# Two transformer blocks with several attention layers and squared-ReLU MLPs

A Trainium2 kernel in Tile, and a series of changes to it. Each change is traced through the code, then its result is given.

The kernel streams weight blocks from HBM, splits each into a high and a low float32r part, and runs one main step per block. An fm step accumulates 24 matmuls of a [128, 256] output in a "lin" tile; a panel step accumulates in both "acc" tiles. Function plan attaches side work such as norms, attention and splits to the main steps: the first list of an entry goes into the middle of a step, the second behind it, sorted by age and rank. PSUM tiles come from three tags, "lin", "acc" and "misc", with two slots each, and "tmp" tiles in SBUF have three slots. Tile derives all waits from the order in which the code issues reads and writes, and a tile gets its slot at its first write.

## The inputs

The reference program's inputs, by name, type and shape:

~~~text
x: float32 [1, 256, 1024]
mem: float32 [1, 256, 1024]
norm_mix_g: float32 [1, 1024]
w_in: float32 [1, 1024, 8192]
conv_w: float32 [1, 3, 1024]
w_conv_out: float32 [1, 1024, 1024]
lambda_q1: float32 [1, 64]
lambda_k1: float32 [1, 64]
lambda_q2: float32 [1, 64]
lambda_k2: float32 [1, 64]
subln_g: float32 [1, 128]
w_attn_out: float32 [1, 1024, 1024]
w_mix_out: float32 [1, 1024, 1024]
rel_bias: float32 [32, 8]
norm_cross_g: float32 [1, 1024]
norm_mem_g: float32 [1, 1024]
w_cq: float32 [1, 1024, 1024]
w_ckv: float32 [1, 1024, 2048]
w_co: float32 [1, 1024, 1024]
norm_ffn_g: float32 [1, 1024]
w_pq: float32 [1, 1024, 2048]
sub_keys: float32 [1, 2, 8, 128, 128]
peer_u: float32 [1, 16384, 1024]
peer_v: float32 [1, 16384, 1024]
final_g: float32 [1024]
mem_2: float32 [1, 256, 1024]
norm_mix_2: float32 [2, 1024]
w_in_2: float32 [2, 1024, 1024]
pool_w_2: float32 [1, 4, 192, 192]
pool_scale_2: float32 [1, 768]
kv_norm_2: float32 [1024]
w_kv_2: float32 [1024, 512]
k_norm_2: float32 [64]
q_norm_2: float32 [1, 64]
sinks_2: float32 [1, 12]
mem_norm_2: float32 [2, 1024]
w_mem_kv_2: float32 [2, 1024, 512]
mem_q_norm_2: float32 [2, 64]
mem_k_norm_2: float32 [2, 64]
w_out_2: float32 [2, 1024, 1024]
norm_mlp_2: float32 [2, 1024]
w_up_2: float32 [2, 1024, 4096]
w_down_2: float32 [2, 4096, 1024]
~~~

## The kernel

This version passes the check below. Parts that the changes do not touch are left out, as marked.

~~~python
import math
from contextlib import ExitStack
import concourse.bass as bass
import concourse.tile as tile
from concourse import mybir
from concourse._compat import with_exitstack
F32 = mybir.dt.float32
F32R = mybir.dt.float32r
F16 = mybir.dt.float16
I32 = mybir.dt.int32
U32 = mybir.dt.uint32
AF = mybir.ActivationFunctionType
OP = mybir.AluOpType
AX = mybir.AxisListType
P = 128
T = 256
KC = 8
NEG = -1e30
OUT = (6, 7, 0, 1, 2, 3, 4, 5)
QSLOT = (0, 3, 1, 4, 2, 5, 6, 9, 7, 10, 8, 11)
PAIRS = ((0, 1), (2, 3), (4, 5), (6, 7))
EARLY, LATE = ((0, 1, 2, 3, 4, 5), (6, 7)), ((0, 1, 4, 5), (2, 3), (6, 7))
PARTS = ((0, 32), (32, 56), (56, 92), (92, 128))
N_FIRST = 64
GSCALE = 2.0 ** 15
_FIELDS = (
    ("g_mix", 8), ("one", 1), ("ident", 128), ("iota", 128), ("blk", 2),
    ("g_cross", 8), ("g_mem", 8), ("g_ffn", 8), ("g_final", 8),
    ("conv", 24), ("subln", 1), ("lamv", 256), ("pool_scale", 6), ("g_kv", 8),
# ... lines 30 to 32 left out
OFF = {}
# ... lines 34 to 37 left out
N_SMALL, N_FAST = _o, 8
def plan(main, units, new_first=False):
    n = max([len(main)] + [a + len(b) for a, b in units])
    rank = lambda f: f.rank
    out = []
    for i in range(n):
        now = sorted(((i - a, b) for a, b in units if 0 <= i - a < len(b)), key=lambda t: t[0])
        mid = sorted((f for k, b in (now if new_first else now[::-1]) for f in b[k][0]), key=rank)
        if i < len(main):
            main[i].mid += mid
            out.append(main[i])
        else:
            out += mid
        out += sorted((f for k, b in now for f in b[k][1]), key=rank)
    return out
def within(main, items, first=0, last=None):
    last = len(main) if last is None else last
    k, n = 0, last - first
    for i in range(n):
        want = (len(items) * (i + 1)) // n
        main[first + i].mid += items[k:want]
        k = want
    return main
@with_exitstack
def tile_two_blocks(ctx: ExitStack, tc: tile.TileContext, d: dict, outT: bass.AP):
    nc = tc.nc
    ctx.enter_context(tc.manual_schedule())
    sb = ctx.enter_context(tc.tile_pool(name="sb", bufs=1))
    pp = ctx.enter_context(tc.tile_pool(name="pp", bufs=1, space=bass.MemoryType.PSUM))
    V, S, TE = nc.vector, nc.scalar, nc.tensor
    hook = d.get("hook")
    if hook: V, S, TE = hook.wrap(V, 'DVE'), hook.wrap(S, 'Activation'), hook.wrap(TE, 'PE')
    WARM = 7
    R_L, R_O, R_S = 2, 1, -1
    WB, LB, RB = 3, 2, 3
    late = []
    def lin_ps(shape):
        return pp.tile(shape, F32, name="lin_ps", tag="lin", bufs=2)
    def acc_ps():
        return pp.tile([P, 2, 512], F32, name="acc_ps", tag="acc", bufs=2)
    def misc_ps(shape):
        return pp.tile(shape, F32, name="misc_ps", tag="misc", bufs=2)
    def tmp(n, tag="tmp", bufs=3, dt=F32):
        return sb.tile([P, n], dt, name=tag, tag=tag, bufs=bufs)
    def mul(out, a, b):
        V.tensor_tensor(out, a, b, op=OP.mult)
    def add(out, a, b):
        V.tensor_tensor(out, a, b, op=OP.add)
    def sub(out, a, b):
        V.tensor_tensor(out, a, b, op=OP.subtract)
    def stt(out, a, s, b, op0, op1):
        V.scalar_tensor_tensor(out, a, s, b, op0=op0, op1=op1)
    def acopy(out, a, scale=1.0):
        S.activation(out, a, AF.Copy, scale=scale)
    small = sb.tile([P, N_SMALL], F32, name="small")
    x = sb.tile([P, KC, T], F32, name="x")
    nc.scalar.dma_start(small[:, :N_FAST], d["small"][:, :N_FAST])
    nc.scalar.dma_start(small[:, N_FAST:], d["small"][:, N_FAST:])
    def C(name, i=0, n=None):
        a, b = OFF[name]
        return small[:, a + i:(b if n is None else a + i + n)]
    ident = C("ident")
    one = C("one")
    hA = [sb.tile([P, KC, T], F32R, name=f"hA{i}") for i in range(2)]
    acc = sb.tile([P, T], F32, name="acc")
    rbc = sb.tile([P, T], F32, name="rbc")
    def part(i, dt=F32):
        a, b = PARTS[i]
        return sb.tile([P, (b - a) * T], dt, name=f"part{i}", tag=f"part{i}", bufs=1)
    class Arena:
        def __init__(self, t):
            self.t, self.o = t, 0
# ... lines 110 to 118 left out
        def __init__(self, run, src=None):
            self.mid, self.hold, self.rank = [], 0, 0
            self.run, self.src, self.label = run, src, getattr(run, 'label', run.__qualname__.split('.<locals>.')[-2])
    def flush():
        while late:
            late.pop(0)()
# ... lines 125 to 129 left out
    def execute(steps, opening):
        lin = [s for s in steps if s.src is not None]
        state = {"load": 0, "hi": 0, "lo": 0}
        def upto(what, f, n):
            while state[what] < min(len(lin), n):
                f(lin[state[what]])
                state[what] += 1
        def load(s):
            s.raw = sb.tile([P, 1024], F32, name="raw", tag="raw", bufs=RB)
            nc.sync.dma_start(s.raw, s.src)
        def high(s):
            s.hi = sb.tile([P, 1024], F32R, name="whi", tag="whi", bufs=WB)
            acopy(s.hi, s.raw)
        def low(s):
            s.lo = sb.tile([P, 1024], F32R, name="wlo", tag="wlo", bufs=LB + 1)
            sub(s.lo, s.raw, s.hi)
# ... lines 146 to 161 left out
            def ahead(n):
                upto("hi", high, n + WB)
                upto("lo", low, n + LB)
                upto("load", load, n + LB + RB)
# ... lines 166 to 173 left out
    def fm(w, c, act, evac, order=EARLY):
        passes = []
        for n in range(len(order) + 1):
            passes += [(k, a, 0) for a in range(2) for ks in order[n:n + 1] for k in ks]
            passes += [(k, 0, 1) for ks in order[max(n - 1, 0):n] for k in ks]
        def run(hi, lo):
            ws = [v.rearrange("p (k n) -> p k n", k=KC) for v in (hi, lo)]
            ps = lin_ps([P, T])
            for n, (k, a, b) in enumerate(passes):
                TE.matmul(ps, ws[a][:, k], act[b][:, k], start=n == 0, stop=n == 3 * KC - 1)
            middle(step)
            evac(c, ps)
        run.label = 'fm:' + evac.__qualname__.split('.<locals>.')[-1 if 'lambda' not in evac.__qualname__ else -2] + str(c)
        step = Step(run, w[c])
        return step
    def tm(w, u, act, evac):
        st = {}
        def half(h):
            def run(hi, lo):
                wh = hi.rearrange("p (k n) -> p k n", k=4)
                wl = lo.rearrange("p (k n) -> p k n", k=4)
                if h == 0:
                    st["ps"] = lin_ps([P, 2, T])
                ps = st["ps"]
                for k in range(4):
                    for tt in range(2):
                        a0 = act[0][:, 4 * h + k, tt * P:(tt + 1) * P]
                        TE.matmul(ps[:, tt], a0, wh[:, k], start=h == 0 and k == 0 and tt == 0, stop=False,
                                  skip_group_check=True)
                        TE.matmul(ps[:, tt], a0, wl[:, k], start=False, stop=False, skip_group_check=True)
                for k in range(4):
                    for tt in range(2):
                        a1 = act[1][:, 4 * h + k, tt * P:(tt + 1) * P]
                        TE.matmul(ps[:, tt], a1, wh[:, k], start=False, stop=h == 1 and k == 3, skip_group_check=True)
                middle(out[h])
                if h == 1:
                    evac(u, ps)
            return run
        out = [Step(half(h), w[u, h]) for h in range(2)]
        return out
    def split(hi, lo, src):
        acopy(hi, src)
        late.append(lambda: sub(lo, src, hi))
    def gain_split(dst, c, src, g):
        acopy(dst[0][:, c], src, scale=g)
        late.append(lambda: stt(dst[1][:, c], src, g, dst[0][:, c], OP.mult, OP.subtract))
    def rsqrt(ms):
        return rsqrt_end(ms, *rsqrt_start(ms))
# ... lines 222 to 235 left out
    def spread_tokens(out, col):
        for tt in range(2):
            TE.transpose(out[:, tt * P:(tt + 1) * P], col(tt), ident)
    def token_sums(key, sq):
        ps = AT["sum", key] = misc_ps([P, 2])
        for tt in range(2):
            TE.matmul(ps[:, tt:tt + 1], sq[:, tt * P:(tt + 1) * P], one, start=True, stop=True)
    def add_square(c, src):
        t = acc if c == 0 else tmp(T, "t1k", 4)
        S.activation(t, src, AF.Square)
        if c:
            late.append(lambda: add(acc, acc, t))
    def fold(sq, n=1024):
        add(sq[:, :n], sq[:, :n], sq[:, n:2 * n])
    def token_scale(key, eps=1e-6):
# ... lines 251 to 253 left out
        R[key] = sb.tile([P, 2], F32, name="r_" + key)
        V.tensor_copy(R[key], y)
    def token_row(key, bc):
        ps = misc_ps([P, T])
        spread_tokens(ps, lambda tt: R[key][:, tt:tt + 1].to_broadcast([P, P]))
        acopy(bc, ps)
    def scaled(r, s, name):
        q = sb.tile([P, 2], F32, name=name)
        V.tensor_scalar(q, r, s, None, op0=OP.mult)
        return q
    steps = []
    R, AT = {}, {}
    def do(f, *a):
        def run():
            if hook: hook.label = f.__name__ + str([q for q in a if isinstance(q, (int, str))])
            f(*a)
        run.label = f.__name__
        return Step(run)
    def ranked(rank, f):
        f.rank = rank
        return f
    def scale_unit(key, sq, bc=None, also=()):
        last = [do(token_scale, key)] + list(also)
        return ([([], [do(token_sums, key, sq)]), (last, [])]
                + ([([], [do(token_row, key, bc)])] if bc is not None else []))
    def dump(name, f):
        if "dbg_" + name in d:
            steps.append(do(lambda: nc.sync.dma_start(d["dbg_" + name], f())))
# ... lines 282 to 305 left out
    def warm_up():
        V.memset(acc, 0.0)
        for _ in range(WARM):
            TE.matmul(lin_ps([P, T]), acc[:, :P], acc, start=True, stop=True)
    def load_x(c):
        nc.sync.dma_start(x[:, c:c + 2], d["xT"][:, c:c + 2])
    def start_norm(c):
        for c in (c, c + 1):
            gain_split(hA, c, x[:, c], C("g_mix", c, 1))
    def start_squares():
        for c in (0, 4):
            S.activation(sq_a[:, c * T:(c + 4) * T], x[:, c:c + 4], AF.Square)
    def start_scales():
# ... lines 319 to 328 left out
        nl = sb.tile([P, 1], F32, name="nlam")
# ... lines 330 to 332 left out
        sg = sb.tile([P, 1], F32, name="subg")
        V.tensor_scalar(sg, C("subln"), 1.0 - (0.8 - 0.6 * math.exp(0.0)), None, op0=OP.mult)
        R["subg"] = sg
    def mem_chunk(c):
        gain_split(r2, c, memx[:, c], C("g_mem", c, 1))
    def mem_square(n):
        S.activation(sq_m[:, 1024 * n:1024 * (n + 1)], memx[:, 4 * n:4 * n + 4], AF.Square)
    def ev_v(dst, rname):
        def f(u, ps):
            for tt in range(2):
                acopy(dst[:, tt, u * T:(u + 1) * T], ps[:, tt], scale=R[rname][:, tt:tt + 1])
        return f
    def ev_copy(dst):
        return lambda c, ps: acopy(dst[:, c], ps)
    def ev_k(dst, bc):
        return lambda c, ps: mul(dst[:, c], ps, bc())
    def ev_cc(c, ps):
        R["tcc"] = tmp(T, "t1k", 4)
        mul(R["tcc"], ps, r2bc)
# ... lines 352 to 359 left out
    def ev_cb(c, ps):
        y = tmp(T)
        mul(y, ps, R["cv"])
        split(r1[0][:, c], r1[1][:, c], y)
# ... lines 364 to 368 left out
    def ev_ga(c, ps):
        t = tmp(T)
        mul(t, ps, rbc)
        S.activation(tha[:, c], t, AF.Tanh, scale=0.5)
# ... lines 373 to 379 left out
    def at_exps(h):
        nb, sm = tmp(4, "nb", 4), tmp(4, "sm", 4)
        for qb, o in ((1, 0), (0, T)):
            nk, s = P * (qb + 1), s_bufs[qb]
# ... lines 384 to 400 left out
    def at_transpose(h):
        ps = misc_ps([P, 2, T])
        for qb in range(2):
            for kb in range(qb + 1):
                TE.transpose(ps[:, kb, qb * P:(qb + 1) * P], s_bufs[qb][:, 0, kb * P:(kb + 1) * P], ident)
        aT = aT_bufs[h % 2]
        acopy(aT[:, 0], ps[:, 0])
        acopy(aT[:, 1, P:], ps[:, 1, P:])
    ms_at = sb.tile([P, 16], F32, name="ms_at")
    def at_out(h):
        aT = aT_bufs[h % 2]
        ps = AT["o"] = misc_ps([P, T])
        TE.matmul(ps, vT[:, 0, h * P:(h + 1) * P], aT[:, 0], start=True, stop=False, skip_group_check=True)
        TE.matmul(ps[:, P:], vT[:, 1, h * P:(h + 1) * P], aT[:, 1, P:], start=False, stop=True,
                  skip_group_check=True)
    def at_square(h):
        V.tensor_copy(o_at[:, h], AT["o"])
        AT["sq"] = tmp(T, "t1k", 4)
        S.activation(AT["sq"], AT["o"], AF.Square)
    def at_sums(h):
        ps = AT["ss"] = misc_ps([P, 2])
        for tt in range(2):
            TE.matmul(ps[:, tt:tt + 1], AT["sq"][:, tt * P:(tt + 1) * P], one, start=True, stop=True)
    def at_mean(h):
        V.tensor_scalar(ms_at[:, 2 * h:2 * h + 2], AT["ss"], 1.0 / 128, 1e-5, op0=OP.mult, op1=OP.add)
    def at_scale():
        AT["r"] = rsqrt(ms_at)
    def at_row(h):
        ps = AT["row"] = misc_ps([P, T])
        spread_tokens(ps, lambda tt: AT["r"][:, 2 * h + tt:2 * h + tt + 1].to_broadcast([P, P]))
    def at_norm(h):
        y = tmp(T)
        stt(y, AT["row"], R["subg"], o_at[:, h], OP.mult, OP.mult)
        split(r2[0][:, h], r2[1][:, h], y)
    sv = [s for u in range(4) for s in tm(d["w_v"], u, hA, ev_v(vT, "mix"))]
    qk = []
    for c in range(KC):
        qk += [fm(d["w_q"], c, hA, ev_copy(qF), order=PAIRS), fm(d["w_k"], c, hA, ev_k(kF, lambda: rbc))]
    conv = []
    for c in range(KC):
        conv += [fm(d["w_cc"], c, hA, ev_cc), fm(d["w_cx"], c, hA, ev_cx), fm(d["w_cb"], c, hA, ev_cb)]
    gates = [fm(d["w_ga"], c, hA, ev_ga) for c in range(KC)] + [fm(d["w_gc"], c, hA, ev_gc) for c in range(KC)]
    ck = [fm(d["w_ck"], c, r2, ev_k(ckF, lambda: rbc)) for c in range(KC)]
    cv_ = [s for u in range(4) for s in tm(d["w_cv"], u, r2, ev_v(cvT, "mem"))]
    units = [(0, [([do(fold, sq_a)], []), ([do(fold, sq_a, 512), do(fold, sq_a, 256)], [])]),
             (2, scale_unit("mix", sq_a, rbc)), (5, [([do(start_scales)], [])]),
             (1, [([do(nc.sync.dma_start, bias, d["relb"])], [])]), (8, [([do(nc.sync.dma_start, memx, d["memT"])], [])]),
             (54, [([do(mem_square, 0), do(mem_square, 1)], []), ([do(fold, sq_m, 1024)], []),
                   ([do(fold, sq_m, 512)], []), ([do(fold, sq_m, 256)], [])]),
             (58, scale_unit("mem", sq_m))]
    for h in range(8):
        units += [(10 + 6 * h, [([], [do(at_logits, h)]), ([do(at_exps, h)], []), ([do(at_probs, h)], []),
                               ([], [do(at_transpose, h)]), ([], [do(at_out, h)]), ([do(at_square, h)], []),
                               ([], [do(at_sums, h)]), ([do(at_mean, h)], [])])]
    units += [(62, [([do(at_scale)], [])])]
    units += [(63, [([do(at_norm, h - 1)] if h else [], [do(at_row, h)] if h < KC else []) for h in range(KC + 1)])]
    def ev_convout(c, ps):
        mul(m1[:, c], ps, thc[:, c])
    def ev_attnout(c, ps):
        t = tmp(T)
        stt(t, tha[:, c], 1.0, ps, OP.add, OP.mult)
        add(t, t, m1[:, c])
        split(r1[0][:, c], r1[1][:, c], t)
    def ev_mix(c, ps):
        stt(x[:, c], ps, 0.5, x[:, c], OP.mult, OP.add)
        gain_split(hA, c, x[:, c], C("g_cross", c, 1))
        add_square(c, x[:, c])
    convout = [fm(d["w_conv_out"], c, r1, ev_convout) for c in range(KC)]
    attnout = [fm(d["w_attn_out"], c, r2, ev_attnout) for c in range(KC)]
    mixout = [fm(d["w_mix_out"], c, r1, ev_mix) for c in range(KC)]
    units += [(66, [([], [do(token_row, "mem", rbc)])])]
    steps += plan(qk[0:3:2] + sv + qk[1:4:2] + qk[4:] + conv + gates + convout, units)
    dump("qF", lambda: qF)
    dump("kF", lambda: kF)
# ... lines 475 to 477 left out
    dump("o_at", lambda: o_at)
    steps += attnout
    steps += plan(mixout, [(0, [([do(mem_chunk, c)], []) for c in range(KC)])])
    dump("x1", lambda: x)
    dump("x1", lambda: x)
    def cross_scales():
        R["rx16"] = scaled(R["cross"], 1.0 / 16, "r_cross16")
    def softmax_rows(ps, scales, nb_scale, e):
        nb, sm = tmp(2, "nb", 4), tmp(2, "sm", 4)
        V.tensor_reduce(nb, ps[:, :, :T], axis=AX.X, op=OP.max, negate=True)
        mul(nb, nb, nb_scale)
        for i in range(2):
            S.activation(e[:, i], ps[:, i, :T], AF.Exp, bias=nb[:, i:i + 1], scale=scales[i],
                         accum_out=sm[:, i:i + 1])
        return sm
    def divide_rows(e, sm):
        V.reciprocal(sm, sm)
        for i in range(2):
            V.tensor_scalar(e[:, i], e[:, i], sm[:, i:i + 1], None, op0=OP.mult)
    def cr_logits(h):
        ps = AT["l"] = acc_ps()
        for tt in range(2):
            for k in range(2):
                TE.matmul(ps[:, tt, :T], qF[:, 2 * h + k, tt * P:(tt + 1) * P], ckF[:, 2 * h + k],
                          start=k == 0, stop=k == 1)
    def cr_exps(h):
        AT["cr", h] = softmax_rows(AT["l"], [R["rx16"][:, tt:tt + 1] for tt in range(2)], R["rx16"], e_bufs[h % 2])
    def cr_probs(h):
        divide_rows(e_bufs[h % 2], AT["cr", h])
    def cr_turn(h):
        tr_pair(e_bufs[h % 2], aT_bufs[h % 2])
    def tr_pair(e, dst):
        ps = acc_ps()[:, 0].rearrange("p (m t) -> p m t", m=2)
        for tt in range(2):
            for m in range(2):
                TE.transpose(ps[:, m, tt * P:(tt + 1) * P], e[:, tt, m * P:(m + 1) * P], ident)
        acopy(dst, ps)
    def cr_out(h):
# ... lines 516 to 520 left out
    def cr_split(h):
        for j in range(2):
            split(r1[0][:, 2 * h + j], r1[1][:, 2 * h + j], AT["o", j])
# ... lines 524 to 531 left out
    def ev_co(c, ps):
        add(x[:, c], ps, x[:, c])
        gain_split(r2, c, x[:, c], C("g_ffn", c, 1))
        add_square(c, x[:, c])
# ... lines 536 to 554 left out
    iota4 = sb.tile([P, P, 4], F16, name="iota4")
    ij16 = rbc.bitcast(F16).rearrange("p (a t) -> p a t", a=2)
    g16 = acc.bitcast(F16).rearrange("p (a t) -> p a t", a=2)
    g_lo = sb.tile([P, T], F32, name="g_lo")
# ... lines 559 to 566 left out
    def hf_chunk(c):
        t = tmp(T)
        stt(t, x[:, c], C("g_ffn", c, 1), rbc, OP.mult, OP.mult)
        split(hA[0][:, c], hA[1][:, c], t)
    def ev_pq(c, ps):
        acopy(qP[:, c], ps)
# ... lines 573 to 587 left out
    def open_part(i):
        a, b = PARTS[i]
        st[i] = part(i).rearrange("p (i t) -> p i t", t=T)
    def where(c):
        for i, (a, b) in enumerate(PARTS):
            if a <= c < b:
                return st[i][:, c - a]
# ... lines 595 to 640 left out
    def tk_tables(c):
        f4 = top_i.rearrange("p (h c) k -> p c k h", c=2)[:, c]
        V.tensor_copy(tab.rearrange("p (a h n) -> p a h n", a=16, h=8),
                      f4.unsqueeze(3).to_broadcast([P, 16, 8, 4]))
# ... lines 645 to 660 left out
    def tk_floats():
        for n in range(2):
            V.tensor_copy(fl[n], d16[:, n])
    def tk_turn():
        AT["tk"] = ps = misc_ps([P, 3, P])
        for n, src in enumerate((fl[0], fl[1], ee)):
            TE.transpose(ps[:, n], src, ident)
# ... lines 668 to 682 left out
    GW = {}
# ... lines 684 to 702 left out
    def gate_low(q):
        hot, gj = GW[q]
        for n in range(4):
            acopy(gj[:, 1, :, n], hot[1][:, :, n], scale=g_lo[:, 4 * q + n:4 * q + n + 1])
# ... lines 707 to 745 left out
    def wa_split(c):
        w = tmp(2 * T, "two", 2, F32R)
        wa[c] = w[:, :T], w[:, T:]
        split(wa[c][0], wa[c][1], where(c))
# ... lines 750 to 767 left out
    B = {}
    def open_b():
# ... lines 770 to 780 left out
        B["gains"] = g = sb.tile([P, KC + 3], F32, name="gains")
# ... lines 782 to 784 left out
        B["nsink"] = sb.tile([P, 12], F32, name="nsink")
        V.tensor_scalar(B["nsink"], C("sinks"), -1.0, None, op0=OP.mult)
    def open_c():
# ... lines 788 to 796 left out
        b3 = Arena(part(3))
        B["pw"] = b3.take(14, P)
        B["swab"] = b3.take(12, T)
        sq = b3.take(KC * T)
        B["sq"] = sq.rearrange("p (c t) -> p c t", c=KC)
        B["sqs"] = sq, b2.t[:, 0:KC * T]
        B["aT"] = [[b3.take(2, T) for _ in range(2)] for _ in range(2)]
        B["aT"] += [[B["sq"][:, 4 * n + 2 * i:4 * n + 2 * i + 2] for i in range(2)] for n in range(2)]
        nc.sync.dma_start(B["pm"], d["pool_m"])
    def mem2_chunk(c):
        S.activation(B["sqm"][:, c * T:(c + 1) * T], B["mem"][:, c], AF.Square)
        for l in range(2):
            gain_split(B["p0"] if l == 0 else B["p1"], c, B["mem"][:, c], C("g_memn2", 8 * l + c, 1))
    def head_sums(key, vals):
        n = len(vals)
        ps = AT["hs", key] = AT["free"].rearrange("p (t n) -> p t n", t=2) if key == "qc" else misc_ps([P, 2, 2 * n])
        for c in range(n):
            for tt in range(2):
                TE.matmul(ps[:, tt, 2 * c:2 * c + 2], AT["sq", key][c][:, tt * P:(tt + 1) * P], C("blk"),
                          start=True, stop=True, skip_group_check=True)
    def head_squares(key, vals):
        AT["sq", key] = [tmp(T, "t1k", 4) for _ in vals]
        for c, v in enumerate(vals):
            S.activation(AT["sq", key][c], v(), AF.Square)
    def head_means(key, rkey, n):
        rcol, a = R[rkey], AT["hs", key]
        r2 = tmp(2, "hs_r2", 2)
        stt(r2, rcol, 1.0 / 64, rcol, OP.mult, OP.mult)
        ms = tmp(16, "hs_ms", 2)[:, :2 * n]
        m3 = ms.rearrange("p (t n) -> p t n", t=2)
        for tt in range(2):
            V.tensor_scalar(m3[:, tt], a[:, tt], r2[:, tt:tt + 1], 1e-6, op0=OP.mult, op1=OP.add)
        AT["hm", key] = ms, rsqrt_start(ms)
    def head_scales(key, rkey, n, whole=True):
        if whole:
            head_means(key, rkey, n)
        ms, (y, t) = AT.pop(("hm", key))
        rsqrt_end(ms, y, t)
        rcol = R[rkey]
        R["h", key] = r = sb.tile([P, 2, n], F32, name="rh_" + key)
        mul(r, y.rearrange("p (t n) -> p t n", t=2), rcol.unsqueeze(2).to_broadcast([P, 2, n]))
    def head_unit(key, rkey, vals, pause=0):
        first, sums = do(head_squares, key, vals), do(head_sums, key, vals)
        return (([([first], []), ([], [sums])] if pause else [([first], [sums])])
                + [([do(head_scales, key, rkey, 2 * len(vals))], [])])
    def k_unit(key, rkey, dst, gain, others=(), slow=False):
        first = 2 * len(others)
        vals = [lambda c=c: B[dst[0]][dst[1]][:, c] if len(dst) > 1 else B[dst[0]][:, c] for c in range(2)]
        def wide():
            AT["wide"] = []
            for c in range(2):
                w = B["me"][1][:, c].rearrange("p (t h n) -> p t h n", t=2, h=2)
                V.tensor_copy(w, R["h", key][:, :, first + 2 * c:first + 2 * c + 2].unsqueeze(3).to_broadcast([P, 2, 2, 64]))
                AT["wide"].append(w)
        def rows():
            ps = AT["rows"] = misc_ps([P, 2, T])
            for c in range(2):
                spread_tokens(ps[:, c], lambda tt: AT["wide"][c][:, tt].rearrange("p h n -> p (h n)"))
        def fin():
            for c in range(2):
                stt(vals[c](), vals[c](), B["gains"][:, gain:gain + 1], AT["rows"][:, c], OP.mult, OP.mult)
        n, (head, (scales, _)) = 2 * len(others) + 4, head_unit(key, rkey, list(others) + vals)
        if slow:
            scales = [do(head_scales, key, rkey, n, False), do(wide)]
            return [head, ([do(head_means, key, rkey, n)], []), (scales, []), ([], [do(rows)]),
                    ([do(fin)], [])]
        return [head, (scales + [do(wide)], []), ([], [do(rows)]), ([do(fin)], [])]
    def ev_to(name, *sub_):
        def f(c, ps):
            a = B[name]
            for i in sub_:
                a = a[i]
            acopy(a[:, c], ps)
        return f
    def ev_tokens(name, l, rkey):
        def f(u, ps):
            a = B[name] if l is None else B[name][l]
            for tt in range(2):
                acopy(a[:, tt], ps[:, tt], scale=R[rkey][:, tt:tt + 1])
        return f
    def later(name):
        return LateB(B, name)
    mk = [[fm(d[f"w_mk{l}"], c, later(f"p{l}"), ev_to("mk", l)) for c in range(2)] for l in range(2)]
    mv = [tm(d[f"w_mv{l}"], 0, later(f"p{l}"), ev_tokens("mv", l, "mem2")) for l in range(2)]
    v_steps = [v_step(c) for c in range(P)]
    n = PARTS[1][1] + 4
    v_steps[n].mid.append(do(open_b))
    within(v_steps, [do(mem2_chunk, c) for c in range(KC)], n + 10, n + 40)
    m = P - 4
    main = v_steps[:m] + mk[0] + v_steps[m:]
    folds = [([do(lambda w=w: fold(B["sqm"], w))], []) for w in (1024, 512, 256)]
    steps += plan(main, [(n + 41, folds), (n + 44, scale_unit("mem2", later("sqm"))), (m + 2, k_unit("mk0", "mem2", ("mk", 0), KC))])
    def ot_evac(tt):
        V.tensor_copy(B["ot"][:, tt, :512], wa["ps"][tt][:, 0])
        acopy(B["ot"][:, tt, 512:], wa["ps"][tt][:, 1])
    def ot_turn():
        AT["ot"] = [acc_ps() for _ in range(2)]
        for c in range(KC):
            ps = AT["ot"][c // 4][:, (c % 4) // 2, (c % 2) * T:(c % 2 + 1) * T]
            for tt in range(2):
                TE.transpose(ps[:, tt * P:(tt + 1) * P], B["ot"][:, tt, c * P:(c + 1) * P], ident)
    def ot_add(n):
        add(x[:, 2 * n:2 * n + 2], AT["ot"][n // 2][:, n % 2].rearrange("p (c t) -> p c t", c=2), x[:, 2 * n:2 * n + 2])
    def ot_split(c):
        gain_split(hA, c, x[:, c], B["gains"][:, c:c + 1])
    def ot_square(n):
        S.activation(B["sqs"][0][:, 1024 * n:1024 * (n + 1)], x[:, 4 * n:4 * n + 4], AF.Square)
    def ot_square_g(c):
        S.activation(B["sqs"][1][:, c * T:(c + 1) * T], x[:, c], AF.Square, scale=C("g_final", c, 1))
    def b_fold(i, n=1024):
        fold(B["sqs"][i], n)
    def ot_sums():
        ps = AT["ots"] = misc_ps([P, 2, 2])
        for tt in range(2):
            for i in range(2):
                TE.matmul(ps[:, tt, i:i + 1], B["sqs"][i][:, tt * P:(tt + 1) * P], one, start=True, stop=True)
    def ot_scales():
        m, r = tmp(4, "ot_m", 1), tmp(2, "ot_r", 1)
        s1, s2_ = AT["ots"][:, :, 0], AT["ots"][:, :, 1]
        V.tensor_scalar(m[:, 0:2], s1, 1.0 / 1024, 1e-6, op0=OP.mult, op1=OP.add)
# ... lines 917 to 920 left out
        for key in ("final", "mix2_0"):
            R[key] = sb.tile([P, 2], F32, name="r_" + key)
        V.tensor_copy(R["final"], y[:, 0:2])
        mul(R["mix2_0"], y[:, 0:2], y[:, 2:4])
    def final_chunk(c):
        stt(x[:, c], x[:, c], C("g_final", c, 1), acc, OP.mult, OP.mult)
    def me_logits(l, c):
        ps = AT["ml", c] = acc_ps()
# ... lines 929 to 965 left out
    def me_split(c):
        split(B["p0"][0][:, 6 + c], B["p0"][1][:, 6 + c], AT["mo", c])
    def mem_att(l, c, key):
        return [([], [do(me_logits, l, c)]), ([do(me_exps, key, c)], []), ([do(me_probs, c)], []),
                ([], [do(me_turn, c)]), ([], [do(me_out, l, c)]), ([do(me_split, c)], [])]
    GRP = ((0, 0), (0, 1), (1, 1), (2, 2), (2, 3), (3, 3))
    def ev_main(u, ps):
        for tt in range(2):
            acopy(B["uT"][:, tt, u * T:(u + 1) * T], ps[:, tt], scale=R["mix2_0"][:, tt:tt + 1])
# ... lines 975 to 995 left out
    def pool_split(pair):
        for oc in range(3):
            c, ps = 3 * pair + oc, AT["po"][:, oc // 2, (oc % 2) * T:(oc % 2 + 1) * T]
            gain_split(B["p0"], c, ps, C("pool_scale", c, 1))
    def pool_unit(pair):
        return [([], [do(pool_mix, pair)]), ([do(pool_split, pair)], [])]
    def ev_out(c, ps):
        add(x[:, c], ps, x[:, c])
        gain_split(hA, c, x[:, c], C("g_mlp2", c, 1))
        add_square(c, x[:, c])
    def panels(w, act, last_evac):
# ... lines 1007 to 1019 left out
        def panel(k):
            def run(hi, lo):
                if k == 0:
                    st_["ps"] = [acc_ps() for _ in range(2)]
                if k < n - 2:
                    for o in range(KC):
                        part_(k, o, hi, lo)
                    middle(step)
                elif k == n - 2:
# ... lines 1029 to 1031 left out
                    middle(step)
                else:
                    def parts(k, *os_):
                        for o in os_:
                            part_(k, o, *((hi, lo) if k == n - 1 else st_["w"]))
                    parts(n - 1, 0, 1, 4, 5)
                    evac(0, 2)
# ... lines 1039 to 1052 left out
    def mlp(l, last_evac, extra=()):
        hid = {}
        key = f"mlp{l}"
        def ev_up(c, ps):
            if c < LAG - 1:
                acopy(B["q"][:, c], ps)
            else:
                up_split(c, ps)
        def up_split(c, a):
            t, q = tmp(T), tmp(T)
            stt(t, a, 0.0, rbc, OP.max, OP.mult)
            h = hid[c] = [B["p1"][i][:, c % KC] for i in range(2)]
            S.activation(h[0], t, AF.Square)
            mul(q, t, t)
            late.append(lambda: sub(h[1], q, h[0]))
        def up_late(c):
            up_split(c, B["q"][:, c])
            flush()
        ups = [fm(d[f"w_up{l}"], c, hA, ev_up, order=LATE if l else EARLY) for c in range(32)]
        downs = panels(d[f"w_down{l}"], lambda k: hid[k], last_evac)
        out = ups[:LAG]
        for k in range(32):
            out += ups[k + LAG:k + LAG + 1] + downs[k:k + 1]
        units = [(2 * l, scale_unit(key, acc, rbc))] + [(LAG - 1 + 2 * c, [([do(up_late, c)], [])]) for c in range(LAG - 1)]
        if l:
            units += [(0, [([do(add_square, c, x[:, c]) for c in range(4 * n, 4 * n + 4)], []) for n in range(2)])]
        return plan(out, units + list(extra))
    LAG = 6
    pq = [fm(d["w_in2_0"], c, hA, lambda c, ps: acopy(B["qm"][:, c - 6], ps)) for c in (6, 7)]
    um = [s for u in range(3) for s in tm(d["w_um"], u, hA, ev_main)]
    qm = [lambda c=c: B["qm"][:, c] for c in range(2)]
    main = mv[0] + mk[1] + pq + um + mv[1]
    def load_b(name, key):
        nc.sync.dma_start(B[name], d[key])
    units = [(3, [([do(load_b, "pw", "pool_w")], [])]), (0, [([], [do(ot_turn)]), ([do(ot_add, n) for n in range(4)], []),
                  ([do(ot_split, c) for c in range(4)] + [do(ot_square, n) for n in range(2)], []),
                  ([do(ot_split, c) for c in range(4, 8)] + [do(ot_square_g, c) for c in range(4)], []),
                  ([do(b_fold, 0)] + [do(ot_square_g, c) for c in range(4, 8)], []),
                  ([do(b_fold, 0, 512), do(b_fold, 0, 256), do(b_fold, 1)], []),
                  ([do(b_fold, 1, 512), do(b_fold, 1, 256)], [do(ot_sums)]), ([do(ot_scales)], []),
                  ([], [do(token_row, "final", acc)])]),
             (6, head_unit("mq0", "mix2_0", qm)), (7, mem_att(0, 0, "mq0")), (8, mem_att(0, 1, "mq0")),
             (8, [([], [do(pool_means, 0)]), ([], []), ([], [do(pool_means, 1)]), ([], []), ([], [do(pool_means, 2)])]),
             (11, pool_unit(0)), (13, pool_unit(1)),
             (12, [([do(final_chunk, c) for c in range(4 * n, 4 * n + 4)], []) for n in range(2)])]
    steps += [do(open_c), do(ot_evac, 0), do(ot_evac, 1)] + plan(main, units)
    dump("x3", lambda: x)
    dump("mk0", lambda: B["mk"][0])
    dump("mv0", lambda: B["mv"][0])
    steps += [fm(d["w_out2_0"], c, later("p0"), ev_out, order=(OUT[:6], OUT[6:])) for c in range(KC)]
    dump("x4", lambda: x)
    dump("cat0", lambda: B["p0"][0].bitcast(F32))
    def ev_down0(o, n):
        for c in range(o, o + n):
            gain_split(hA, c, x[:, c], C("g_mix2", 8 + c, 1))
    steps += mlp(0, ev_down0, [(20, k_unit("mk1", "mem2", ("mk", 1), KC + 1, slow=True)),
                               (30, [([do(load_b, "swab", "swab")], [])])])
    dump("x5", lambda: x)
    pr = [fm(d["w_in2_1"], c, hA, ev_to("q")) for c in range(6)]
    pq = [fm(d["w_in2_1"], c, hA, lambda c, ps: acopy(B["qm"][:, c - 6], ps), order=LATE) for c in (6, 7)]
    ks = [fm(d["w_k2"], c, later("p1"), ev_to("k")) for c in range(2)]
    vs = tm(d["w_v2"], 0, later("p1"), ev_tokens("v", None, "mix2_1"))
    def kv_split(c):
        gain_split(B["p1"], c, x[:, c], C("g_kv", c, 1))
    def sw_logits(c):
        if c < 3:
            ps = acc_ps()
            AT["sl", c] = [ps[:, i] for i in range(2)]
        else:
            AT["sl", c] = [AT.pop("spare") if (c, i) == (3, 0) else misc_ps([P, 3 * P]) for i in range(2)]
        for i in range(2):
            o = i * 64
            for qb, at in ((1, 0), (0, T)):
                nk = P * (qb + 1)
                TE.matmul(AT["sl", c][i][:, at:at + nk], B["q"][o:o + 64, c, qb * P:(qb + 1) * P], B["k"][o:o + 64, c // 3, :nk],
                          start=qb == 1, stop=qb == 0, skip_group_check=True)
    def sw_exps(c, key, n):
        r = R["h", key][:, :, 2 * n:2 * n + 2]
        nb, sm, es = tmp(4, "nb", 4), tmp(4, "sm", 4), tmp(4, "es", 4)
        n2, e2 = nb.rearrange("p (b i) -> p b i", b=2), es.rearrange("p (b i) -> p b i", b=2)
        sink, nsink = (v[:, 2 * c:2 * c + 2].unsqueeze(1).to_broadcast([P, 2, 2]) for v in (C("sinks"), B["nsink"]))
        for qb, at in ((1, 0), (0, T)):
            nk, s = P * (qb + 1), B["s"][c % 4][:, :, at:at + P * (qb + 1)]
            for i in range(2):
                stt(s[:, i, :nk], AT["sl", c][i][:, at:at + nk], r[:, qb, i:i + 1], B["swab"][:, 2 * c + i, T - nk:],
                    OP.mult, OP.add)
            V.tensor_reduce(nb[:, 2 * qb:2 * qb + 2], s[:, :, :nk], axis=AX.X, op=OP.max, negate=True)
        V.tensor_tensor(n2, n2, nsink, op=OP.min)
        add(e2, sink, n2)
        for qb, at in ((1, 0), (0, T)):
            nk, s = P * (qb + 1), B["s"][c % 4][:, :, at:at + P * (qb + 1)]
            for i in range(2):
                n = 2 * qb + i
                S.activation(s[:, i, :nk], s[:, i, :nk], AF.Exp, bias=nb[:, n:n + 1], accum_out=sm[:, n:n + 1])
        S.activation(es, es, AF.Exp)
        AT["sw", c] = sm, es
    def sw_probs(c):
        sm, es = AT["sw", c]
        add(sm, sm, es)
        V.reciprocal(sm, sm)
        for qb, at in ((1, 0), (0, T)):
            nk, s = P * (qb + 1), B["s"][c % 4][:, :, at:at + P * (qb + 1)]
            for i in range(2):
                r = sm[:, 2 * qb + i:2 * qb + i + 1]
                V.tensor_scalar(s[:, i, :nk], s[:, i, :nk], r, None, op0=OP.mult)
    def sw_turn(c):
        if c == 0:
            AT["t0"] = acc_ps()
        for i in range(2):
            ps = lin_ps([P, 2, T]) if c else AT["t0"][:, i].rearrange("p (k t) -> p k t", k=2)
            for qb in range(2):
                for kb in range(qb + 1):
                    o = kb * P + (0 if qb else T)
                    TE.transpose(ps[:, kb, qb * P:(qb + 1) * P], B["s"][c % 4][:, i, o:o + P], ident)
            acopy(B["aT"][c % 4][i][:, 0], ps[:, 0])
            acopy(B["aT"][c % 4][i][:, 1, P:], ps[:, 1, P:])
    def sw_out(c):
        ps = AT["so", c] = lin_ps([P, T])
        for i in range(2):
            kv = QSLOT[2 * c + i] // 3
            o = ps[i * 64:(i + 1) * 64]
            TE.matmul(o, B["v"][:, 0, kv * 64:(kv + 1) * 64], B["aT"][c % 4][i][:, 0], start=True, stop=False,
                      skip_group_check=True)
            TE.matmul(o[:, P:], B["v"][:, 1, kv * 64:(kv + 1) * 64], B["aT"][c % 4][i][:, 1, P:], start=False,
                      stop=True, skip_group_check=True)
    def sw_split(c):
        split(B["p0"][0][:, c], B["p0"][1][:, c], AT["so", c])
    def swa(c, key, n):
        turn = [([do(sw_probs, c)], []), ([], [do(sw_turn, c)])] if c < 3 else [([do(sw_probs, c)], [do(sw_turn, c)])]
        return [([], [ranked(R_L, do(sw_logits, c))]), ([do(sw_exps, c, key, n)], [])] + turn + [
                ([], [ranked(R_O, do(sw_out, c))]), ([ranked(R_S, do(sw_split, c))], [])]
    def spare():
        AT["spare"] = ps = misc_ps([P, 512])
        AT["free"] = ps[:, 3 * P:3 * P + 12]
    qs = [lambda c=c: B["q"][:, c] for c in range(6)]
    def x_square(n):
        S.activation(B["sq"][:, 4 * n:4 * n + 4], x[:, 4 * n:4 * n + 4], AF.Square)
    units = [(0, [([do(kv_split, c) for c in range(4 * n, 4 * n + 4)], []) for n in range(2)]),
             (0, [([do(x_square, n)], []) for n in range(2)] + [([do(b_fold, 0)], []), ([do(b_fold, 0, 512), do(b_fold, 0, 256)], [])]),
             (4, scale_unit("mix2_1", LateB(B, None, lambda: B["sqs"][0]))),
             (4, k_unit("qa", "mix2_1", ("k",), KC + 2, qm)),
             (5, mem_att(1, 0, "qa")), (6, mem_att(1, 1, "qa")), (7, head_unit("qb", "mix2_1", qs[:3])),
             (12, [([], [do(spare)])]), (12, head_unit("qc", "mix2_1", qs[3:]))]
    at = ((7, "qb", 0), (9, "qb", 1), (10, "qb", 2), (12, "qc", 0), (13, "qc", 1), (14, "qc", 2))
    at = ((8, "qb", 0),) + at[1:]
    units += [(n, swa(c, *key)) for c, (n, *key) in enumerate(at)]
    def ev_out1(o, n):
        for c in range(o, o + n):
            gain_split(hA, c, x[:, c], C("g_mlp2", 8 + c, 1))
    wo = panels(d["w_out2_1"], lambda k: [B["p0"][i][:, OUT[k]] for i in range(2)], ev_out1)
    steps += plan(pq + ks + pr[:3] + vs + pr[3:] + wo, units, new_first=True)
    dump("x6", lambda: x)
    dump("cat1", lambda: B["p0"][0].bitcast(F32))
    def ev_down1(o, n):
        nc.sync.dma_start(outT[o:o + n].rearrange("c p t -> p c t"), x[:, o:o + n])
    steps += mlp(1, ev_down1)
    xs = [lambda c=c: load_x(c) for c in range(0, KC, 2)]
    norms = [lambda c=c: start_norm(c) for c in range(0, KC, 2)]
    execute(steps, [xs[0], "load", xs[1], xs[2], "load", xs[3], "load", norms[0], "hi", "lo", norms[1], norms[2], "hi",
                    norms[3], "lo", start_squares, "hi"])
class LateB:
    def __init__(self, B, name, get=None):
        self.get = get or (lambda: B[name])
    def __getitem__(self, i):
        return self.get()[i]
def _layout(inputs):
    import numpy as np
    def c(a):
        return np.ascontiguousarray(np.asarray(a), dtype=None)
    def fm(w):
        n = w.shape[1] // P
        return c(w.reshape(KC, P, n, P).transpose(2, 1, 0, 3).reshape(n, P, 1024))
    def tmw(w):
        u = w.shape[1] // T
        return c(w.reshape(2, 4, P, u, T).transpose(3, 0, 2, 1, 4).reshape(u, 2, P, 1024))
    def tok(a):
        return c(np.asarray(a).reshape(T, KC, P).transpose(2, 1, 0))
# ... lines 1230 to 1233 left out
    for n, name in enumerate(("cb", "cc", "cx", "q", "k", "v", "gc", "ga")):
        part = w[:, n * 1024:(n + 1) * 1024]
        out["w_" + name] = tmw(part) if name == "v" else fm(part)
    for name in ("w_conv_out", "w_attn_out", "w_mix_out", "w_cq", "w_co", "w_pq"):
        out[name] = fm(i[name][0])
# ... lines 1239 to 1244 left out
    for l in range(2):
# ... lines 1246 to 1248 left out
        out[f"w_in2_{l}"] = fm(win)
        out[f"w_out2_{l}"] = fm(wout) if l == 0 else c(wout.reshape(KC, P, 1024)[list(OUT)])
        out[f"w_mk{l}"] = fm(i["w_mem_kv_2"][l][:, :256])
        out[f"w_mv{l}"] = tmw(i["w_mem_kv_2"][l][:, 256:])
# ... lines 1253 to 1288 left out
    def put(name, a):
        lo, hi = OFF[name]
        s[:, lo:hi] = a
    def cols(g):
        return np.asarray(g).reshape(-1, P).T
# ... lines 1294 to 1311 left out
def kernel(**inputs):
# ... lines 1313 to 1318 left out
    for name, a in lay.items():
        arrays[f"in_{name}_dram"] = a
        aps[name] = nc.dram_tensor(f"in_{name}_dram", a.shape, mybir.dt.from_np(a.dtype), kind="ExternalInput").ap()
    out = nc.dram_tensor("out_0_dram", (KC, P, T), F32, kind="ExternalOutput").ap()
# ... lines 1323 to 1328 left out
~~~

## The check

Each version is built for the chip and then run in the instruction-level simulator with its race detector on. The run must end, and the outputs must be finite and agree with the reference within bounds. A version can fail by a data race (a PSUM bank conflict among them), a semaphore race, a deadlock, NaN or inf, wrong values, a read of memory that it has not written, or a refusal by the build. The simulator fills memory that was never written with NaN and refuses most reads of bytes that still belong to an earlier tile. Tile gives a tile its slot at its first write; tiles of one tag take their slots in the order in which the code first writes them, while other ready work may be reordered; a deadlock over slots is found when the kernel is built.

## Change 1, to the kernel above

~~~diff
--- before.py
+++ after.py
@@ -68,7 +68,6 @@
     hook = d.get("hook")
     if hook: V, S, TE = hook.wrap(V, 'DVE'), hook.wrap(S, 'Activation'), hook.wrap(TE, 'PE')
     WARM = 7
-    R_L, R_O, R_S = 2, 1, -1
     WB, LB, RB = 3, 2, 3
     late = []
     def lin_ps(shape):
@@ -845,7 +844,7 @@
         def wide():
             AT["wide"] = []
             for c in range(2):
-                w = B["me"][1][:, c].rearrange("p (t h n) -> p t h n", t=2, h=2)
+                w = tmp(2 * P, "tmp").rearrange("p (t h n) -> p t h n", t=2, h=2)
                 V.tensor_copy(w, R["h", key][:, :, first + 2 * c:first + 2 * c + 2].unsqueeze(3).to_broadcast([P, 2, 2, 64]))
                 AT["wide"].append(w)
         def rows():
@@ -1156,10 +1155,8 @@
                 r = sm[:, 2 * qb + i:2 * qb + i + 1]
                 V.tensor_scalar(s[:, i, :nk], s[:, i, :nk], r, None, op0=OP.mult)
     def sw_turn(c):
-        if c == 0:
-            AT["t0"] = acc_ps()
         for i in range(2):
-            ps = lin_ps([P, 2, T]) if c else AT["t0"][:, i].rearrange("p (k t) -> p k t", k=2)
+            ps = lin_ps([P, 2, T])
             for qb in range(2):
                 for kb in range(qb + 1):
                     o = kb * P + (0 if qb else T)
@@ -1179,8 +1176,8 @@
         split(B["p0"][0][:, c], B["p0"][1][:, c], AT["so", c])
     def swa(c, key, n):
         turn = [([do(sw_probs, c)], []), ([], [do(sw_turn, c)])] if c < 3 else [([do(sw_probs, c)], [do(sw_turn, c)])]
-        return [([], [ranked(R_L, do(sw_logits, c))]), ([do(sw_exps, c, key, n)], [])] + turn + [
-                ([], [ranked(R_O, do(sw_out, c))]), ([ranked(R_S, do(sw_split, c))], [])]
+        return [([], [do(sw_logits, c)]), ([do(sw_exps, c, key, n)], [])] + turn + [
+                ([], [do(sw_out, c)]), ([do(sw_split, c)], [])]
     def spare():
         AT["spare"] = ps = misc_ps([P, 512])
         AT["free"] = ps[:, 3 * P:3 * P + 12]
~~~

The change removes the ranks from swa, takes the sw_turn tiles of the first pair from lin_ps instead of acc_ps, and places the copies made by wide in "tmp" tiles. Two things are to be checked: whether the unranked order in plan lets every "acc" and "lin" slot be released before its next tile needs it, and whether the w tiles survive until rows without blocking up_split.

In the plan with `new_first=True`, as in every plan, unranked items behind a step go newest first. `sw_logits(0)`, `(1)` and `(2)` take "acc" tiles behind steps 8, 9 and 10; the `stt` calls of `sw_exps` read them in the middles of 9, 10 and 11, before `st_["ps"]` takes both slots at step 12. They now precede `me_turn` and `me_out` behind these steps, but each holds one slot, and the other passes on as `me_turn` is copied out. `sw_turn(0)`, behind step 11, finds the "lin" tiles of the `fm` steps already copied out, and from step 12 no main step of this plan takes "lin". `sw_turn` empties each tile before its next one. `AT["so", c]` keeps one of the two slots until `sw_split` in the next middle, so the other keeps circulating.

In `mlp(0)`, `wide` in the middle of step 22 fills two of three "tmp" slots. `up_split` gives the third to `t`, and `mul(q, t, t)` waits. `upto("lo", low, n + LB)` with `LB = 2` issued the low weights of step 23 ahead of that `mul`. The PE finishes step 23, `rows` behind it reads the w tiles, and `q` gets a slot.

Verdict: it passes the check.

Result: the version passed the check.

## Change 2, on top of change 1

~~~diff
--- before.py
+++ after.py
@@ -67,7 +67,7 @@
     V, S, TE = nc.vector, nc.scalar, nc.tensor
     hook = d.get("hook")
     if hook: V, S, TE = hook.wrap(V, 'DVE'), hook.wrap(S, 'Activation'), hook.wrap(TE, 'PE')
-    WARM = 7
+    WARM = 9
     WB, LB, RB = 3, 2, 3
     late = []
     def lin_ps(shape):
@@ -857,7 +857,7 @@
         n, (head, (scales, _)) = 2 * len(others) + 4, head_unit(key, rkey, list(others) + vals)
         if slow:
             scales = [do(head_scales, key, rkey, n, False), do(wide)]
-            return [head, ([do(head_means, key, rkey, n)], []), (scales, []), ([], [do(rows)]),
+            return [head, ([do(head_means, key, rkey, n)], []), (scales, []), ([], []), ([], [do(rows)]),
                     ([do(fin)], [])]
         return [head, (scales + [do(wide)], []), ([], [do(rows)]), ([do(fin)], [])]
     def ev_to(name, *sub_):
~~~

The change raises WARM from 7 to 9 and puts an empty step between wide and rows in the slow form of k_unit. Two things are to be checked: whether the added warm_up matmuls leave the "lin" slots free for the steps that follow, and whether the PE can reach rows while up_split and low wait behind "tmp" slots that the w tiles hold.

`warm_up` takes a "lin" tile for each of `WARM` matmuls. Each is `start=True, stop=True` and has no reader, so its slot is free when the matmul ends. Nine tiles pass through two slots and leave both free.

In `mlp(0)` the slow unit starts at 20: `wide` is in the middle of step 22, the empty entry falls on 23, and `rows` stands behind step 24. `wide` fills two of three "tmp" slots. The evac of step 22, `up_split(14, ps)`, gives the third to `t`, and `mul(q, t, t)` needs a fourth. `t` stays until that `mul` reads it; the w tiles stay until `rows`.

On the PE, `rows` follows step 24, whose matmuls need `s.lo`. With `LB = 2`, `low` for step 24 is issued behind step 22's evac, and `tc.manual_schedule()` keeps VectorE's instructions in the order in which the code issues them. So `mul` waits for `rows`, `rows` for `low`, and `low` for `mul`. The raw tiles of steps 24 to 26 fill `RB = 3` slots and the next load waits too. The build deadlocks.

Verdict: it deadlocks.

Result: the version deadlocked.

~~~text
DeadlockException: Deadlock detected!
Tile tmp_16077 (needed by I-16080, InstTensorTensor from kernel.py::82) is waiting for a slot of tag 'tmp' (without tag= or offset=, a tile's tag is its name) of pool 'sb' (bufs=3); all of that tag's slots are held by tmp_16072, tmp_16074, tmp_16076.
Tile raw_16085 (needed by I-16086, InstDMACopy from kernel.py::138) is waiting for a slot of tag 'raw' (without tag= or offset=, a tile's tag is its name) of pool 'sb' (bufs=3); all of that tag's slots are held by raw_15951, raw_15991, raw_16040.
If the tiles on a line above must be live at the same time, raise bufs= for their tag or give some of them another tag.
  line 1320, in kernel: with tile.TileContext(nc) as tc:
~~~

## Change 3, to the kernel above

~~~diff
--- before.py
+++ after.py
@@ -68,7 +68,7 @@
     hook = d.get("hook")
     if hook: V, S, TE = hook.wrap(V, 'DVE'), hook.wrap(S, 'Activation'), hook.wrap(TE, 'PE')
     WARM = 7
-    R_L, R_O, R_S = 2, 1, -1
+    R_L, R_O, R_S = 1, 2, -1
     WB, LB, RB = 3, 2, 3
     late = []
     def lin_ps(shape):
@@ -1156,10 +1156,8 @@
                 r = sm[:, 2 * qb + i:2 * qb + i + 1]
                 V.tensor_scalar(s[:, i, :nk], s[:, i, :nk], r, None, op0=OP.mult)
     def sw_turn(c):
-        if c == 0:
-            AT["t0"] = acc_ps()
         for i in range(2):
-            ps = lin_ps([P, 2, T]) if c else AT["t0"][:, i].rearrange("p (k t) -> p k t", k=2)
+            ps = lin_ps([P, 2, T])
             for qb in range(2):
                 for kb in range(qb + 1):
                     o = kb * P + (0 if qb else T)
~~~

The change swaps the values of R_L and R_O and takes the sw_turn tiles of the first pair from lin_ps instead of acc_ps. Two things are to be checked: whether the "lin" slots used by sw_turn(0) are released in time for the neighbouring fm step and sw_out, and whether sw_logits, now ahead of sw_out, can obtain its "misc" slots without waiting on work queued behind sw_out.

Steps 9, 10 and 11 of the plan with `new_first=True` are `fm` steps; each takes one "lin" tile, which `ev_to("q")` copies out. `sw_turn(0)`, behind step 11, takes two "lin" tiles in turn, each emptied by two `acopy` calls. Step 12 begins the panels, which accumulate in "acc", so no later main step of this plan asks for "lin". Behind step 12, `sw_turn(1)` and then `sw_out(0)` reuse the slots as those copies end. Neither slot depends on later PE work.

With ranks 1 and 2, the order behind step 12 is `spare`, `head_sums`, `sw_turn(1)`, `sw_logits(3)`, `sw_out(0)`. The spare tile and one `misc_ps` fill both "misc" slots. `sw_logits(4)`, behind step 13, needs both again; `head_scales` and the `stt` calls of `sw_exps(3)` read them in the middle of step 13. `sw_split(0)` leads that middle and needs `sw_out(0)`, which the PE reaches before step 13. `sw_logits(5)` waits on `sw_exps(4)`, and the split ahead of that needs `sw_out(1)` from behind step 13. No wait points to a later PE item.

Verdict: it passes the check.

Result: the version passed the check.

## Change 4, to the kernel above

~~~diff
--- before.py
+++ after.py
@@ -68,7 +68,7 @@
     hook = d.get("hook")
     if hook: V, S, TE = hook.wrap(V, 'DVE'), hook.wrap(S, 'Activation'), hook.wrap(TE, 'PE')
     WARM = 7
-    R_L, R_O, R_S = 2, 1, -1
+    R_L, R_O, R_S = 1, 2, 0
     WB, LB, RB = 3, 2, 3
     late = []
     def lin_ps(shape):
~~~

The change sets R_L, R_O and R_S to 1, 2 and 0, so that sw_logits precedes sw_out within a step and sw_split loses its early place. Two things are to be checked: whether sw_split and its late subtraction read AT["so", c] before a later "lin" tile needs that slot, and whether sw_logits can obtain its slots without waiting on work that depends on sw_out.

At rank 0, `sw_split` sorts by age, so the middle of step 13 runs `head_scales`, `sw_exps(3)`, `sw_split(0)`. `sw_out(0)` wrote `AT["so", 0]` behind step 12 and it holds one of two "lin" slots. Behind step 13, `sw_turn(2)` takes its two tiles one after the other, each emptied by its own `acopy` calls, so the second slot can serve both and then `sw_out(1)`. The copy of `sw_split(0)` is issued in the middle of 13, and its late subtraction before step 14, whose panel reads `B["p0"][i][:, OUT[k]]` with OUT[2] = 0. The first slot is thus released before the items behind step 14 need it, and each later pair repeats these distances.

Behind step 12, `sw_logits(3)` at rank 1 precedes `sw_out(0)` at rank 2 and takes the spare tile and one more "misc" tile. `sw_logits(4)` needs both slots again; `sw_exps(3)`, which frees them, stands ahead of `sw_split(0)` and waits on the logits and `head_scales`. Neither depends on `sw_out`. `sw_logits(5)` waits on `sw_exps(4)` alike.

Verdict: it passes the check.

Result: the version passed the check.

## Change 5, on top of change 4

~~~diff
--- before.py
+++ after.py
@@ -68,7 +68,7 @@
     hook = d.get("hook")
     if hook: V, S, TE = hook.wrap(V, 'DVE'), hook.wrap(S, 'Activation'), hook.wrap(TE, 'PE')
     WARM = 7
-    R_L, R_O, R_S = 1, 2, 0
+    R_L, R_O, R_S = 1, 2, -1
     WB, LB, RB = 3, 2, 3
     late = []
     def lin_ps(shape):
@@ -1073,11 +1073,11 @@
         out = ups[:LAG]
         for k in range(32):
             out += ups[k + LAG:k + LAG + 1] + downs[k:k + 1]
-        units = [(2 * l, scale_unit(key, acc, rbc))] + [(LAG - 1 + 2 * c, [([do(up_late, c)], [])]) for c in range(LAG - 1)]
+        units = [(2 * l, scale_unit(key, acc, rbc)), (LAG - 1, [([do(up_late, c)], []) for c in range(LAG - 1)])]
         if l:
-            units += [(0, [([do(add_square, c, x[:, c]) for c in range(4 * n, 4 * n + 4)], []) for n in range(2)])]
+            units += [(0, [([do(add_square, c, x[:, c]) for c in range(KC)], [])])]
         return plan(out, units + list(extra))
-    LAG = 6
+    LAG = 5
     pq = [fm(d["w_in2_0"], c, hA, lambda c, ps: acopy(B["qm"][:, c - 6], ps)) for c in (6, 7)]
     um = [s for u in range(3) for s in tm(d["w_um"], u, hA, ev_main)]
     qm = [lambda c=c: B["qm"][:, c] for c in range(2)]
~~~

The change sets R_S to -1, lowers LAG to 5, runs up_late on consecutive steps, and puts all eight add_square calls of the second layer in one step. Two things are to be checked: whether the four "t1k" slots can serve eight add_square calls with late additions, and whether token_row has written rbc for the layer before up_late(0) and the first direct up_split read it.

For the second layer, `add_square(0, ...)` writes `acc` itself and the other seven calls each take a "t1k" tile, of which there are four. The fifth of these seven squares on the ScalarE waits for a slot, and the late `add(acc, acc, t)` of the first tile frees it. Those additions need only `acc` and squares already issued, so the tiles drain, and `token_sums` behind step 2 reads the full sum.

With l = 1, `scale_unit(key, acc, rbc)` starts at 2: `token_sums` behind step 2, `token_scale` in the middle of 3, `token_row` behind step 4. `LAG - 1` is now 4, so `up_late(0)` is in the middle of step 4. `ev_up` for c = 4 no longer satisfies `c < LAG - 1` and calls `up_split` in step 4's evac. Both run `stt(t, a, 0.0, rbc, OP.max, OP.mult)` ahead of `token_row`, so they take the row that `token_row` wrote for "mlp0". The bytes are written, so nothing refuses the read. Chunks 0 and 4 of 32 carry the wrong factor, squared, into the down projection: wrong values.

Verdict: it gives wrong values.

Result: the version gave wrong values.

~~~text
output 0 (1, 256, 1024): relative error 1.525e+00 (under 2e-2 is asked for); farthest at (0, 0, 286): 2296.164794921875 for 57.07707977294922
~~~
